# A change to a kernel

A Trainium2 kernel in Tile for eight cores. Each change is traced through the code before it is run; then its result is given, and at the end why.

## The inputs

From the reference program:

~~~python
D_MODEL = 2048
BATCH = 1
SEQ = 256
DEPTH = 1
CHUNK = 64
N_META = 16
ATT_HEADS = 16
ATT_HEAD_DIM = 128
ATT_WIDTH = ATT_HEADS * ATT_HEAD_DIM
CONV_WIDTH = D_MODEL
CONV_GROUPS = 16
CONV_K = 3
Q_BLOCK = 128
EPS = 1e-6
_IN_SIZES = (ATT_WIDTH, ATT_WIDTH, ATT_WIDTH, ATT_HEADS, ATT_WIDTH,
             CONV_WIDTH, CONV_WIDTH, CONV_WIDTH, CONV_WIDTH, D_MODEL, D_MODEL)
N_IN = 4 * ATT_WIDTH + ATT_HEADS + 4 * CONV_WIDTH + 2 * D_MODEL
kernel_name = "fox_shortconv_gated_hybrid_block"
_drawn_inputs = setup_float32
def setup_float32(seed: int = 0) -> dict:
    key = jax.random.key(0)
    ks = jax.random.split(key, 11)
    f32 = jnp.float32
    x = jax.random.normal(ks[0], (BATCH, SEQ, D_MODEL), f32)
    meta_tokens = jax.random.normal(ks[1], (N_META, D_MODEL), f32)
    norm_gain = 1.0 + 0.01 * jax.random.normal(ks[2], (DEPTH, D_MODEL), f32)
    w_in = jax.random.normal(ks[3], (DEPTH, D_MODEL, N_IN), f32) * D_MODEL ** -0.5
    b_f = (jnp.linspace(1.0, 6.0, ATT_HEADS, dtype=f32)[None, :]
           + 0.1 * jax.random.normal(ks[4], (DEPTH, ATT_HEADS), f32))
    conv_w = jax.random.normal(ks[5], (DEPTH, CONV_K, CONV_WIDTH), f32) * CONV_K ** -0.5
    w_att_o = jax.random.normal(ks[6], (DEPTH, ATT_WIDTH, D_MODEL), f32) * ATT_WIDTH ** -0.5
    w_conv_o = jax.random.normal(ks[7], (DEPTH, CONV_WIDTH, D_MODEL), f32) * CONV_WIDTH ** -0.5
    w_out = jax.random.normal(ks[8], (DEPTH, D_MODEL, D_MODEL), f32) * D_MODEL ** -0.5
    final_gain = 1.0 + 0.01 * jax.random.normal(ks[9], (D_MODEL,), f32)
    return {"x": x, "meta_tokens": meta_tokens, "norm_gain": norm_gain, "w_in": w_in,
            "b_f": b_f, "conv_w": conv_w, "w_att_o": w_att_o, "w_conv_o": w_conv_o,
            "w_out": w_out, "final_gain": final_gain}
def setup_float32(seed=0):
    import zlib
    import numpy as np
    out = dict(_drawn_inputs(seed))
    spreads = {}
    factors = {}
    for name, (base, spread) in spreads.items():
        noise = np.random.default_rng([zlib.crc32(name.encode()), seed]).standard_normal(out[name].shape)
        drawn = base * np.exp(spread * noise) if base else spread * noise
        out[name] = __import__('jax').numpy.asarray(drawn.astype(out[name].dtype))
    for name, factor in factors.items():
        out[name] = (out[name] * factor).astype(out[name].dtype)
    return out
def setup_inputs():
    return {k: jnp.asarray(v).astype(jnp.bfloat16) for k, v in setup_float32(0).items()}
~~~

## The kernel

This version passes the check below.

~~~python
import concourse.bass as bass
from concourse import mybir
from concourse.replica_groups import get_cc_xor_peer_info
from concourse.masks import make_causal_mask, make_identity
AF = mybir.ActivationFunctionType
ALU = mybir.AluOpType
BF = mybir.dt.bfloat16
F32 = mybir.dt.float32
AX = mybir.AxisListType
D = 2048
KB = 16
NM = 16
L = 256
T = NM + L
EPS = 1e-6
OFF = dict(q=0, k=2048, v=4096, f=6144, z=6160, u=8208, gb=10256, gc=12304, zc=14352, ma=16400, mc=18448)
def input_shard_spec():
    r8 = ("core_a", "core_b", "hbm")
    return {
        "b_f": (None, r8),
        "conv_w": (None, None, r8),
        "w_att_o": (None, None, r8),
        "w_conv_o": (None, None, r8),
    }
def kernel(tc, ins, outs):
    nc = tc.nc
    out = outs[0]
    with (
        tc.sbuf_pool(name="const", bufs=1) as cp,
        tc.sbuf_pool(name="wts", bufs=1) as wp,
        tc.sbuf_pool(name="act", bufs=1) as ap_,
        tc.sbuf_pool(name="tmp", bufs=2) as tp,
        tc.tile_pool(name="dram", bufs=1, space=bass.MemoryType.DRAM) as dp,
        tc.psum_pool(name="psp", bufs=4) as psp,
        tc.psum_pool(name="psa", bufs=2) as psa,
        tc.psum_pool(name="pst", bufs=2) as pst,
    ):
        with tc.manual_schedule():
            _body(tc, nc, ins, out, cp, wp, ap_, tp, dp, psp, psa, pst)
def _body(tc, nc, ins, out, cp, wp, ap_, tp, dp, psp, psa, pst):
    ALL = [list(range(8))]
    PIECES = [(0, 128), (128, 64), (192, 64)]
    TOK = [(0, NM), (NM, 128), (NM + 128, 128)]
    x = ins["x"]
    xr = ap_.tile([128, 2, D], BF, name="xr")
    mr = ap_.tile([128, 2, 128], BF, name="mr")
    gc_rows = cp.tile([16, 128], BF, name="gc_rows")
    def load_x(eng, c):
        s = bass.ts(c, 512)
        eng.dma_start(out=xr[:, :, s], in_=x[0, :, s].rearrange("(t p) d -> p t d", p=128))
    load_x(nc.sync, 0)
    pid = nc.sync.partition_id()
    nc.scalar.dma_start(out=gc_rows[:], in_=ins["norm_gain"][0].rearrange("(a b) -> a b", b=128))
    load_x(nc.scalar, 1)
    nc.scalar.preload_act_table_set("natural_log_exp_and_others")
    warm = cp.tile([128, 512], BF, name="warm", tag="sqjB")
    nc.vector.memset(warm[:], 0.0)
    wps = psa.tile([128, 512], F32, name="att")
    for i in range(5):
        nc.tensor.matmul(wps[:], lhsT=warm[:, 0:128], rhs=warm[:], start=True, stop=True)
    ident = cp.tile([128, 128], BF, name="ident")
    make_identity(nc, ident[:])
    bfb = cp.tile([128, 2], BF, name="bfb")
    fgb = cp.tile([128, 128], BF, name="fgb")
    fgw = cp.tile([128, 256], BF, name="fgw")
    cw_cols = cp.tile([128, 6], BF, name="cw_cols")
    vs = [None] + [ap_.tile([128, 256], BF, name=f"v{i}") for i in (1, 2)]
    vmeta = ap_.tile([128, 4, 128], BF, name="vmeta")
    nc.gpsimd.memset(vmeta[:], 0.0)
    pmeta = ap_.tile([128, 4, 32], BF, name="pmeta")
    nc.gpsimd.memset(pmeta[:], 0.0)
    mm = cp.tile([128, T], BF, name="mm")
    nc.vector.memset(mm[:, 0 : NM + 128], 0.0)
    make_causal_mask(nc, mm[:, NM + 128 : T], mask_val=-1e30)
    bm = [cp.tile([128, T + NM + 128], F32, name=f"bm{h}") for h in range(2)]
    onesr = cp.tile([2, T], F32, name="onesr")
    nc.vector.memset(onesr[:], 1.0)
    msx = cp.tile([128, 3], F32, name="msx")
    nc.vector.memset(msx[:], 1.0)
    ssx = cp.tile([128, 2, 4], F32, name="ssx")
    ssr = cp.tile([128, 2], F32, name="ssr")
    mhalf = cp.tile([128, 3], F32, name="mhalf")
    nc.vector.memset(mhalf[:], -0.5)
    epst = cp.tile([128, 1], F32, name="epst")
    nc.vector.memset(epst[:], EPS)
    fl = cp.tile([128, 3, 2], F32, name="fl")
    nc.vector.memset(fl[:], 0.0)
    nlp = cp.tile([128, 3, 128], BF, name="nlp")
    nc.vector.memset(nlp[:], 0.0)
    cb = cp.tile([128, T], BF, name="cb")
    nc.vector.memset(cb[:], 0.0)
    identf = cp.tile([128, 128], F32, name="identf")
    nc.vector.tensor_copy(out=identf[:], in_=ident[:])
    selv = cp.tile([128, 2], F32, name="selv")
    nc.vector.tensor_tensor(out=selv[:], in0=ident[:, 0:2], in1=ident[:, 32:34], op=ALU.add)
    nc.vector.tensor_tensor(out=selv[:], in0=selv[:], in1=ident[:, 64:66], op=ALU.add)
    sel = [cp.tile([128, 128], BF, name=f"sel{h}") for h in range(2)]
    for h in range(2):
        nc.vector.tensor_copy(out=sel[h][:], in_=selv[:, h : h + 1].to_broadcast([128, 128]))
    mself = cp.tile([128, NM], F32, name="mself")
    nc.vector.tensor_reduce(out=mself[:], in_=identf[:].rearrange("p (k t) -> p t k", k=8), op=ALU.add, axis=AX.X)
    msel = cp.tile([128, 8, NM], BF, name="msel")
    nc.vector.tensor_copy(out=msel[:], in_=mself[:].unsqueeze(1).to_broadcast([128, 8, NM]))
    onesb = cp.tile([128, 128], BF, name="onesb")
    nc.vector.memset(onesb[:], 1.0)
    W = {}
    win = ins["w_in"][0].rearrange("(k p) n -> p k n", p=128)
    issued = []
    def wdma(out_, in_):
        d = nc.sync.dma_start(out=out_, in_=in_)
        if len(issued) >= 3:
            tc.add_manual_dep(d.ins, issued[-3].ins.name, mybir.DependencyInfo(mybir.DependencyClass.Sync, mybir.DependencyReason.DATA), reason="weight stream depth")
        issued.append(d)
    def wtile(key, h):
        if key not in W:
            n = 258 if key == "v" else 256
            W[key] = [wp.tile([128, 8, n], BF, name=f"w_{key}{i}") for i in range(2)]
        return W[key][h]
    def load_w(key, h):
        t = wtile(key, h)
        wdma(t[:, :, 0:256], win[:, 8 * h : 8 * h + 8, bass.ds(pid * 256 + OFF[key], 256)])
        if key == "v":
            with nc.allow_non_contiguous_dma(reason="two forget columns"):
                wdma(t[:, :, 256:258], win[:, 8 * h : 8 * h + 8, bass.ds(pid * 2 + OFF["f"], 2)])
    def load_o(key, src):
        v = src[0].rearrange("(k p) n -> p k n", p=128)
        for h in range(2):
            wdma(wtile(key, h)[:], v[:, 8 * h : 8 * h + 8, :])
    def load_4(key, c):
        es = bass.ds(4 * (c % 2), 4)
        return nc.sync.dma_start(out=wtile(key, c // 2)[:, es, :], in_=win[:, bass.ts(c, 4), bass.ds(pid * 256 + OFF[key], 256)])
    for c in range(4):
        load_4("q", c)
        if c < 2:
            load_x(nc.sync, c + 2)
    for h in range(2):
        nc.sync.dma_start(out=mr[:, h, :], in_=ins["meta_tokens"][:, bass.ts(h, 1024)].rearrange("t (k c) -> k t c", k=8))
    for c in range(4):
        issued.append(load_4("k", c))
    for key in ("u", "gc", "v", "z", "gb", "zc", "ma", "mc"):
        for h in range(2):
            load_w(key, h)
        if key == "gc":
            with nc.allow_non_contiguous_dma(reason="six taps a channel"):
                nc.sync.dma_start(out=cw_cols[:], in_=ins["conv_w"][0].rearrange("j (a p) -> p (j a)", p=128))
        if key == "v":
            nc.sync.dma_start(out=bfb[:], in_=ins["b_f"][0:1, :].to_broadcast([128, 2]))
    for h in range(2):
        nc.sync.dma_start(out=fgw[:, bass.ts(h, 128)], in_=ins["final_gain"][bass.ds(pid * 128 + 1024 * h, 128)].unsqueeze(0).to_broadcast([128, 128]))
        nc.sync.dma_start(out=fgb[64 * h : 64 * h + 64, :], in_=ins["final_gain"][bass.ds(pid * 128 + 1024 * h, 128)].unsqueeze(0).to_broadcast([64, 128]))
    load_o("co", ins["w_conv_o"])
    load_o("ao", ins["w_att_o"])
    vo = ins["w_out"][0].rearrange("(k p) n -> p k n", p=128)
    def load_wo(h, g, after=None):
        wdma(wtile("wo", h)[:, :, bass.ts(g, 128)], vo[:, 8 * h : 8 * h + 8, bass.ds(pid * 128 + 1024 * g, 128)])
        if after is not None:
            tc.add_manual_dep(issued[-1].ins, after.ins.name, mybir.DependencyInfo(mybir.DependencyClass.Sync, mybir.DependencyReason.DATA), reason="exchange first")
    xres0 = ap_.tile([128, 2, 128], BF, name="xres0")
    xres1 = ap_.tile([128, 2, 128], BF, name="xres1")
    for g in range(2):
        nc.sync.dma_start(out=xres0[:, g, :], in_=x[0, 0:128, bass.ds(pid * 128 + 1024 * g, 128)])
        nc.sync.dma_start(out=xres1[:, g, :], in_=x[0, 128:256, bass.ds(pid * 128 + 1024 * g, 128)])
    def wk(key, kb):
        return W[key][kb // 8][:, kb % 8, :]
    gps = pst.tile([128, 16], BF, name="tr")
    nc.tensor.transpose(gps[:], gc_rows[:], ident[0:16, 0:16])
    gv = cp.tile([128, 16], F32, name="gv")
    nc.vector.tensor_copy(out=gv[:], in_=gps[:])
    hT = ap_.tile([128, KB, T], BF, name="hT")
    def meta_t():
        ps = psa.tile([128, 2, 128], BF, name="att")
        for h in range(2):
            nc.tensor.transpose(ps[:, h, :], mr[:, h, :], ident[:])
        for h in range(2):
            ks = bass.ts(h, 8)
            nc.vector.tensor_tensor(out=hT[:, ks, 0:NM], in0=ps[:, h, :].rearrange("p (k t) -> p k t", k=8), in1=gv[:, ks].unsqueeze(2).to_broadcast([128, 8, NM]), op=ALU.mult)
    def x_t(kp):
        pool, nm_ = (psp, "proj") if kp < 2 else (pst, "tr")
        ps = pool.tile([128, 2, L], BF, name=nm_)
        for e in range(2):
            c = bass.ts(2 * kp + e, 128)
            nc.tensor.transpose(ps[:, e, 0:128], xr[:, 0, c], ident[:])
            nc.tensor.transpose(ps[:, e, 128:L], xr[:, 1, c], ident[:])
        if kp % 2 == 0:
            nc.vector.tensor_tensor(out=hT[:, 2 * kp : 2 * kp + 2, NM:T], in0=ps[:], in1=gv[:, 2 * kp : 2 * kp + 2].unsqueeze(2).to_broadcast([128, 2, L]), op=ALU.mult)
        else:
            for e in range(2):
                kb = 2 * kp + e
                if kb == 15:
                    nc.vector.tensor_scalar(out=hT[:, kb, NM:T], in0=ps[:, e, :], scalar1=gv[:, kb : kb + 1], scalar2=None, op0=ALU.mult)
                else:
                    nc.scalar.activation(hT[:, kb, NM:T], ps[:, e, :], AF.Copy, scale=gv[:, kb : kb + 1])
    def proj(key, j, lo, n, within=None, at=8):
        ps = psp.tile([128, n], F32, name="proj")
        for kb in range(KB):
            if kb == at and within is not None:
                within()
            nc.tensor.matmul(ps[:], lhsT=wk(key, kb)[:, bass.ts(j, 128)], rhs=hT[:, kb, lo : lo + n], start=(kb == 0), stop=(kb == KB - 1))
        return ps
    def own(n, nm, bufs):
        return tp.tile([128, n], F32, name=nm, tag=nm, bufs=bufs)
    def f32t(n, nm):
        return tp.tile([128, n], F32, name=nm, tag="f32t", bufs=8)
    qk = [("q", 0, NM, L), ("q", 1, NM, L), ("k", 0, 0, T), ("k", 1, 0, T)]
    qkp = {}
    def qk_part(i, lo_, hi_):
        key, j, lo, n = qk[i]
        if i not in qkp:
            qkp[i] = psp.tile([128, n], F32, name="proj")
        ps = qkp[i]
        for kb in range(lo_, hi_):
            nc.tensor.matmul(ps[:], lhsT=wk(key, kb)[:, bass.ts(j, 128)], rhs=hT[:, kb, lo : lo + n], start=(kb == 0), stop=(kb == KB - 1))
    def q_pair(kb):
        for i in range(2):
            qk_part(i, kb, kb + 2)
    junk_t = [cp.tile([128, 512], BF, name="sqjA"), cp.tile([128, 256], BF, name="sqjC"), cp.tile([128, 512], BF, name="sqjB")]
    def x_sq(row, c):
        xs = xr[:, row, bass.ts(c, 512)]
        if row == 0:
            nc.scalar.activation(junk_t[0][:], xs, AF.Square, accum_out=ssx[:, 0, c : c + 1])
        else:
            nc.vector.scalar_tensor_tensor(out=junk_t[2][:], in0=xs, scalar=1.0, in1=xs, op0=ALU.mult, op1=ALU.mult, accum_out=ssx[:, 1, c : c + 1])
    for kp in range(4):
        x_t(kp)
    x_sq(0, 0)
    x_sq(1, 0)
    x_sq(1, 1)
    for c in range(4):
        q_pair(4 * c)
        if c == 3:
            meta_t()
        q_pair(4 * c + 2)
        if c < 2:
            x_t(2 * c + 4)
            x_t(2 * c + 5)
            x_sq(0, c + 1)
            x_sq(1, c + 2)
            if c == 1:
                x_sq(0, 3)
    ssp = cp.tile([128, 1], F32, name="ssp")
    mrf = mr[:].rearrange("p h c -> p (h c)")
    nc.vector.scalar_tensor_tensor(out=junk_t[1][:], in0=mrf, scalar=1.0, in1=mrf, op0=ALU.mult, op1=ALU.mult, accum_out=ssp[:])
    qk_part(2, 0, 4)
    sph = cp.tile([128, 2], BF, name="sph")
    nc.vector.tensor_copy(out=sph[:, 0:1], in_=ssp[:])
    nc.vector.tensor_tensor(out=sph[:, 1:2], in0=ssp[:], in1=sph[:, 0:1], op=ALU.subtract)
    qk_part(3, 0, 2)
    mps = psa.tile([128, 1], F32, name="att")
    for e in range(2):
        nc.tensor.matmul(mps[:], lhsT=msel[:].rearrange("p k t -> p (k t)"), rhs=sph[:, e : e + 1], start=(e == 0), stop=(e == 1))
    qk_part(3, 2, 4)
    for i in (2, 3):
        qk_part(i, 4, 8)
    bps = psa.tile([128, T], F32, name="att")
    qk_part(2, 8, 16)
    dgh, dgl = {}, {}
    nc.vector.tensor_reduce(out=ssr[:], in_=ssx[:], op=ALU.add, axis=AX.X)
    nc.vector.tensor_scalar(out=msx[:, 1:3], in0=ssr[:], scalar1=1.0 / D, scalar2=EPS, op0=ALU.mult, op1=ALU.add)
    nc.vector.tensor_scalar(out=msx[0:NM, 0:1], in0=mps[0:NM, :], scalar1=1.0 / D, scalar2=EPS, op0=ALU.mult, op1=ALU.add)
    rsx = cp.tile([128, 3], F32, name="rsx")
    nc.gpsimd.tensor_tensor(out=rsx[:], in0=msx[:], in1=mhalf[:], op=ALU.pow)
    rs = {i: rsx[0 : TOK[i][1], i : i + 1] for i in range(3)}
    for i in (0, 1, 2):
        n = TOK[i][1]
        dgh[i] = cp.tile([128, n], BF, name=f"dgh{i}")
        nc.vector.tensor_scalar(out=dgh[i][:], in0=ident[:, 0:n], scalar1=rsx[:, i : i + 1], scalar2=None, op0=ALU.mult)
    for i in (0, 1, 2):
        n = TOK[i][1]
        dgl[i] = cp.tile([128, n], BF, name=f"dgl{i}")
        nc.vector.scalar_tensor_tensor(out=dgl[i][:], in0=ident[:, 0:n], scalar=rsx[:, i : i + 1], in1=dgh[i][:], op0=ALU.mult, op1=ALU.subtract)
    for b in range(3):
        o_, n_ = TOK[b]
        nc.tensor.matmul(bps[:, o_ : o_ + n_], lhsT=onesb[:], rhs=dgh[b][:], start=True, stop=False)
        nc.tensor.matmul(bps[:, o_ : o_ + n_], lhsT=onesb[:], rhs=dgl[b][:], start=False, stop=True)
    qk_part(3, 8, 16)
    rsb = cp.tile([128, T], F32, name="rsb")
    nc.vector.tensor_copy(out=rsb[:], in_=bps[:])
    qT = ap_.tile([128, 2, L], BF, name="qT")
    kT = ap_.tile([128, 2, T], BF, name="kT")
    for j in range(2):
        nc.vector.scalar_tensor_tensor(out=qT[:, j, :], in0=qkp[j][:], scalar=128.0 ** -0.5, in1=rsb[:, NM:T], op0=ALU.mult, op1=ALU.mult)
    for j in range(2):
        nc.vector.tensor_tensor(out=kT[:, j, :], in0=qkp[2 + j][:], in1=rsb[:], op=ALU.mult)
    rsb2 = cp.tile([128, T], F32, name="rsb2")
    nc.vector.tensor_tensor(out=rsb2[:], in0=rsb[:], in1=rsb[:], op=ALU.mult)
    t1s = {}
    def conv_u(j):
        pu = proj("u", j, NM - 2, L + 2)
        t1s[j] = own(L + 2, "t1", 2)
        nc.vector.tensor_tensor(out=t1s[j][:], in0=pu[:], in1=rsb2[:, NM - 2 : T], op=ALU.mult)
    conv_u(0)
    conv_u(1)
    def v_forget():
        for i in (0, 1, 2):
            o_, n = TOK[i]
            ps = psp.tile([128, 258], F32, name="proj")
            if i == 0:
                for kk in range(4):
                    for g in range(4):
                        kb = 4 * g + kk
                        nc.tensor.matmul(ps[32 * g : 32 * g + NM, :], lhsT=hT[:, kb, 0:NM], rhs=wk("v", kb), start=(kk == 0), stop=(kk == 3))
                src = tp.tile([NM, 258], F32, name="vm", tag="f32t", bufs=8)
                nc.vector.tensor_copy(out=src[:], in_=ps[0:NM, :])
                for g in range(1, 4):
                    nxt = tp.tile([NM, 258], F32, name="vm", tag="f32t", bufs=8)
                    nc.vector.tensor_tensor(out=nxt[:], in0=ps[32 * g : 32 * g + NM, :], in1=src[:], op=ALU.add)
                    src = nxt
            else:
                for kb in range(KB):
                    nc.tensor.matmul(ps[:], lhsT=hT[:, kb, o_ : o_ + n], rhs=wk("v", kb), start=(kb == 0), stop=(kb == KB - 1))
                src = ps
            nc.vector.scalar_tensor_tensor(out=fl[0:n, i, :], in0=src[:, 256:258], scalar=rs[i], in1=bfb[0:n, :], op0=ALU.mult, op1=ALU.add)
            if i == 0:
                vm = src
            else:
                nc.scalar.activation(vs[i][0:n, :], src[:, 0:256], AF.Copy, scale=rs[i])
        ab = cp.tile([128, 6], F32, name="ab")
        flf = fl[:].rearrange("p a b -> p (a b)")
        nc.vector.scalar_tensor_tensor(out=ab[:], in0=flf, scalar=-1.0, in1=flf, op0=ALU.mult, op1=ALU.min)
        ex = cp.tile([128, 6], F32, name="ex")
        nc.scalar.activation(ex[:], ab[:], AF.Exp)
        lnv = cp.tile([128, 6], F32, name="lnv")
        nc.scalar.activation(lnv[:], ex[:], AF.Ln, bias=1.0)
        for r in range(4):
            nc.scalar.activation(vmeta[32 * r : 32 * r + NM, r, :], vm[:, bass.ts(r // 2, 128)], AF.Copy, scale=rs[0])
        mx = cp.tile([128, 6], F32, name="mx")
        nc.vector.tensor_scalar(out=mx[:], in0=flf, scalar1=-1.0, scalar2=0.0, op0=ALU.mult, op1=ALU.max)
        nl = cp.tile([128, 3, 2], F32, name="nl")
        nc.vector.tensor_tensor(out=nl[:].rearrange("p a b -> p (a b)"), in0=mx[:], in1=lnv[:], op=ALU.add)
        for lo, hi, n in ((0, 1, NM), (1, 3, 128)):
            nc.vector.tensor_copy(out=nlp[0:n, lo:hi, 0:2], in_=nl[0:n, lo:hi, :])
            nc.vector.tensor_tensor(out=nlp[0:n, lo:hi, 32:34], in0=nl[0:n, lo:hi, :], in1=nlp[0:n, lo:hi, 0:2], op=ALU.subtract)
    a_mine = ap_.tile([128, 2, L], BF, name="a_mine")
    c_mine = ap_.tile([128, 2, L], BF, name="c_mine")
    a_all = ap_.tile([128, 8, 2, L], BF, name="a_all", tag="xr")
    c_all = ap_.tile([128, 8, 2, L], BF, name="c_all")
    m_mine = [ap_.tile([128, 2, n], BF, name=f"m_mine{i}") for i, (_, n) in enumerate(PIECES)]
    m_all = [wp.tile([128, 8, 2, n], BF, name=f"m_all{i}", tag=f"w_{('k0', 'k1', 'v0')[i]}") for i, (_, n) in enumerate(PIECES)]
    o_all = [ap_.tile([128, 8, 65 + i // 2], F32, name=f"o_all{i}") for i in range(4)]
    o_mine = [t[:, 0, :] for t in o_all]
    for i in range(4):
        nc.gpsimd.memset(o_all[i][:, 1:8, :], 0.0)
    with tc.collective(
        replica_groups=ALL,
        shared_outs=[a_all[:], c_all[:]] + [t[:] for t in m_all] + [t[:, 1:8, :] for t in o_all],
        sems=8,
    ) as cc:
        def gather(slot, every, mine, pat):
            inc = cc.remote_dma_broadcast_einops(every, mine, remote_sem=cc.sems[slot], repeat=pat)
            cc.wait_inc(cc.sems[slot], inc, acquire=[every])
        cwv = cp.tile([128, 6], F32, name="cwv")
        nc.vector.tensor_copy(out=cwv[:], in_=cw_cols[:])
        acc4 = {}
        cus = {}
        def conv_cu(j, pg):
            cu = f32t(L + 2, "cu")
            nc.vector.tensor_tensor(out=cu[:], in0=pg[:], in1=t1s[j][:], op=ALU.mult)
            cus[j] = cu
        def conv_taps(j):
            cu = cus[j]
            cw = [cwv[:, 2 * i + j : 2 * i + j + 1] for i in range(3)]
            a1 = f32t(L, "a1")
            nc.scalar.activation(a1[:], cu[:, 0:L], AF.Copy, scale=cw[0])
            a2 = f32t(L, "a2")
            nc.vector.scalar_tensor_tensor(out=a2[:], in0=cu[:, 1 : L + 1], scalar=cw[1], in1=a1[:], op0=ALU.mult, op1=ALU.add)
            a3 = f32t(L, "a3")
            nc.vector.scalar_tensor_tensor(out=a3[:], in0=cu[:, 2 : L + 2], scalar=cw[2], in1=a2[:], op0=ALU.mult, op1=ALU.add)
            acc4[j] = own(L, "a4", 2)
            nc.gpsimd.tensor_tensor(out=acc4[j][:], in0=a3[:], in1=rsb[:, NM:T], op=ALU.mult)
        bias, sps, pns, sbs, nms, pes, sms = {}, {}, {}, {}, {}, {}, {}
        def att_cum():
            cum = pst.tile([128, T], F32, name="tr")
            for i in range(3):
                o_, n = TOK[i]
                nc.tensor.matmul(cum[:, o_ : o_ + n], lhsT=nlp[:, i, :], rhs=ident[:, 0:n], start=True, stop=True)
            c0 = tp.tile([2, T], F32, name="c0", tag="f32t", bufs=8)
            nc.vector.tensor_copy(out=c0[:], in_=cum[32:34, :])
            c1 = tp.tile([2, T], F32, name="c1", tag="f32t", bufs=8)
            cr = tp.tile([2, T], F32, name="cr", tag="f32t", bufs=8)
            nc.vector.tensor_tensor(out=cr[:], in0=cum[0:2, :], in1=c0[:], op=ALU.add)
            nc.vector.tensor_tensor_scan(out=c1[:], data0=onesr[:], data1=cr[:], initial=0.0, op0=ALU.mult, op1=ALU.add)
            nc.vector.tensor_copy(out=cb[0:2, :], in_=c1[:])
            c2 = tp.tile([2, T], F32, name="c2", tag="f32t", bufs=8)
            nc.vector.tensor_tensor(out=c2[:], in0=c1[:], in1=cb[0:2, :], op=ALU.subtract)
            nc.vector.tensor_copy(out=cb[32:34, :], in_=c2[:])
            nc.vector.tensor_tensor(out=cb[64:66, :], in0=c2[:], in1=cb[32:34, :], op=ALU.subtract)
        bcs = {}
        def att_bias():
            for h in range(2):
                bcs[h] = pst.tile([128, T], F32, name="tr")
                nc.tensor.matmul(bcs[h][:], lhsT=sel[h][:], rhs=cb[:], start=True, stop=True)
        def att_bias_mask(h):
            nc.vector.tensor_tensor(out=bm[h][:, 0 : NM + 128], in0=bcs[h][:, 0 : NM + 128], in1=mm[:, 128:T], op=ALU.add)
            nc.vector.tensor_tensor(out=bm[h][:, NM + 128 :], in0=bcs[h][:], in1=mm[:], op=ALU.add)
        def att_s(h, qt):
            kn = NM + 128 * (qt + 1)
            s = psa.tile([128, T], F32, name="att")
            nc.tensor.matmul(s[:, 0:kn], lhsT=qT[:, h, bass.ts(qt, 128)], rhs=kT[:, h, 0:kn], start=True, stop=True)
            sps[h, qt] = s
        def att_sm1(h, qt):
            kn = NM + 128 * (qt + 1)
            s = sps[h, qt]
            nm = tp.tile([128, 1], F32, name="nm")
            lo = 0 if qt == 0 else NM + 128
            t = tp.tile([128, T], F32, name="t")
            nc.vector.tensor_tensor_reduce(out=t[:, 0:kn], in0=s[:, 0:kn], in1=bm[h][:, lo : lo + kn], scale=-1.0, scalar=3.0e38, op0=ALU.add, op1=ALU.min, accum_out=nm[:])
            p = tp.tile([128, T], BF, name="p")
            sm = tp.tile([128, 1], F32, name="sm")
            nc.scalar.activation(p[:, 0:kn], t[:, 0:kn], AF.Exp, bias=nm[:], scale=-1.0, accum_out=sm[:])
            pes[h, qt], sms[h, qt] = p, sm
        def att_sm2(h, qt):
            kn = NM + 128 * (qt + 1)
            ri = tp.tile([128, 1], F32, name="ri")
            nc.vector.reciprocal(out=ri[:], in_=sms[h, qt][:])
            pn = ap_.tile([128, T], BF, name=f"pn{h}{qt}")
            nc.vector.tensor_scalar(out=pn[:, NM:kn], in0=pes[h, qt][:, NM:kn], scalar1=ri[:], scalar2=None, op0=ALU.mult)
            nc.vector.tensor_scalar(out=pmeta[:, 2 * h + qt, 0:NM], in0=pes[h, qt][:, 0:NM], scalar1=ri[:], scalar2=None, op0=ALU.mult)
            pns[h, qt] = pn
        pTs, adone = {}, {}
        def att_t(h, qt):
            nk = qt + 1
            tps = pst.tile([128, 2, 128], BF, name="tr")
            for i in range(nk):
                nc.tensor.transpose(tps[:, i, :], pns[h, qt][:, TOK[i + 1][0] : TOK[i + 1][0] + 128], ident[:])
            pT = tp.tile([128, 2, 128], BF, name="pT", bufs=4)
            nc.vector.tensor_copy(out=pT[:, 0:nk, :], in_=tps[:, 0:nk, :])
            pTs[h, qt] = pT
        def att_tm():
            tps = psa.tile([128, 128], BF, name="att")
            nc.tensor.transpose(tps[:], pmeta[:].rearrange("p r c -> p (r c)"), ident[:])
            pT = ap_.tile([128, 128], BF, name="pTm")
            nc.vector.tensor_copy(out=pT[:], in_=tps[:])
            pTs["meta"] = pT
        def att_pv(h, gz):
            ops = psa.tile([128, 256], F32, name="att")
            for qt in range(2):
                for i in range(1, qt + 2):
                    nc.tensor.matmul(ops[:, bass.ts(qt, 128)], lhsT=vs[i][:, bass.ts(h, 128)], rhs=pTs[h, qt][:, i - 1, :], start=(i == 1), stop=False)
                nc.tensor.matmul(ops[:, bass.ts(qt, 128)], lhsT=vmeta[:, 2 * h + qt, :], rhs=pTs["meta"][:], start=False, stop=True)
            adone[h] = nc.vector.tensor_tensor(out=a_mine[:, h, :], in0=ops[:], in1=gz[:], op=ALU.mult)
        def evac_z(ps):
            zs = own(L, "zs", 4)
            nc.vector.tensor_tensor(out=zs[:], in0=ps[:], in1=rsb[:, NM:T], op=ALU.mult)
            return zs
        def silu(zs):
            sg = f32t(L, "sg")
            nc.scalar.activation(sg[:], zs[:], AF.Sigmoid)
            gz = own(L, "gz", 2)
            nc.vector.tensor_tensor(out=gz[:], in0=zs[:], in1=sg[:], op=ALU.mult)
            return gz
        def conv_out(j, pb):
            o5 = own(L, "o5", 2)
            nc.vector.tensor_tensor(out=o5[:], in0=pb[:], in1=acc4[j][:], op=ALU.mult)
            return o5
        for j in range(2):
            conv_cu(j, proj("gc", j, NM - 2, L + 2))
            conv_taps(j)
        v_forget()
        zs0 = evac_z(proj("z", 0, NM, L))
        zs1 = evac_z(proj("z", 1, NM, L, att_cum, 2))
        pb0 = proj("gb", 0, NM, L)
        att_bias()
        for h in range(2):
            att_bias_mask(h)
        o5 = [conv_out(0, pb0)]
        for qt in range(2):
            att_s(0, qt)
        for qt in range(2):
            att_sm1(0, qt)
        pb1 = proj("gb", 1, NM, L)
        for qt in range(2):
            att_sm2(0, qt)
        o5.append(conv_out(1, pb1))
        for qt in range(2):
            att_s(1, qt)
        for qt in range(2):
            att_sm1(1, qt)
        pzc0 = proj("zc", 0, NM, L)
        for qt in range(2):
            att_sm2(1, qt)
        zsc0 = evac_z(pzc0)
        for qt in range(2):
            att_t(0, qt)
        pzc1 = proj("zc", 1, NM, L, att_tm)
        gz0 = silu(zs0)
        cdone = []
        def c_out(j, gz):
            cdone.append(nc.vector.tensor_tensor(out=c_mine[:, j, :], in0=o5[j][:], in1=gz[:], op=ALU.mult))
        gzc = silu(zsc0)
        c_out(0, gzc)
        for qt in range(2):
            att_t(1, qt)
        gz1 = silu(zs1)
        att_pv(0, gz0)
        c_out(1, silu(evac_z(pzc1)))
        gather(1, c_all[:], c_mine[:], "R p j t -> S p R j t")
        sgm = {}
        sg_all = cp.tile([128, 4, L], F32, name="sg_all", tag="sqjA")
        for key in ("ma", "mc"):
            for j in range(2):
                ps = proj(key, j, NM, L)
                if (key, j) == ("ma", 0):
                    att_pv(1, gz1)
                    gather(0, a_all[:], a_mine[:], "R p j t -> S p R j t")
                zs = evac_z(ps)
                sg = sg_all[:, 2 * (key == "mc") + j, :]
                nc.scalar.activation(sg, zs[:], AF.Sigmoid)
                sgm[key, j] = sg
                if (key, j) == ("ma", 0):
                    load_wo(0, 0, adone[1])
                    load_wo(1, 0)
                    load_wo(0, 1)
        nc.scalar.preload_act_table_set("sqrt_and_others")
        def branch(key, every, j, o_, n):
            ps = psp.tile([128, n], F32, name="proj")
            for kb in range(KB):
                nc.tensor.matmul(ps[:], lhsT=wk(key, kb)[:, bass.ts(j, 128)], rhs=every[:, kb // 2, kb % 2, o_ : o_ + n], start=(kb == 0), stop=(kb == KB - 1))
            return ps
        mdone = {}
        def merge(i):
            o_, n = PIECES[i]
            ycs = []
            for j in range(2):
                yc = branch("co", c_all, j, o_, n)
                y1 = tp.tile([128, n], F32, name="y1", tag="y1", bufs=4)
                nc.vector.tensor_tensor(out=y1[:], in0=yc[:], in1=sgm["mc", j][:, o_ : o_ + n], op=ALU.mult)
                ycs.append(y1)
            for j in range(2):
                ya = branch("ao", a_all, j, o_, n)
                y2 = tp.tile([128, n], F32, name="y2", tag="y2")
                nc.vector.tensor_tensor(out=y2[:], in0=ya[:], in1=sgm["ma", j][:, o_ : o_ + n], op=ALU.mult)
                mdone[i] = nc.vector.tensor_tensor(out=m_mine[i][:, j, :], in0=ycs[j][:], in1=y2[:], op=ALU.add)
            gather(2 + i, m_all[i][:], m_mine[i][:], "R p j t -> S p R j t")
        def outp_mm(i):
            if i == 0:
                ps = []
                for g in range(2):
                    pg = psp.tile([128, 128], F32, name="proj")
                    nc.tensor.matmul(pg[:], lhsT=ident[:], rhs=xres0[:, g, :], start=True, stop=False)
                    for kb in range(KB):
                        nc.tensor.matmul(pg[:], lhsT=m_all[0][:, kb // 2, kb % 2, :], rhs=wk("wo", kb)[:, bass.ts(g, 128)], start=False, stop=(kb == KB - 1))
                    ps.append(pg)
            else:
                ps = psp.tile([128, 128], F32, name="proj")
                for g in range(2):
                    nc.tensor.matmul(ps[64 * g : 64 * g + 64, :], lhsT=ident[:, bass.ts(i - 1, 64)], rhs=xres1[:, g, :], start=True, stop=False)
                for kb in range(KB):
                    for g in range(2):
                        nc.tensor.matmul(ps[64 * g : 64 * g + 64, :], lhsT=m_all[i][:, kb // 2, kb % 2, :], rhs=wk("wo", kb)[:, bass.ts(g, 128)], start=False, stop=(kb == KB - 1))
            return ps
        def outp_evac(i, ps):
            for g in range(2 if i == 0 else 1):
                pg = ps[g] if i == 0 else ps
                gain = fgw[:, bass.ts(g, 128)] if i == 0 else fgb[:]
                o = o_mine[g if i == 0 else i + 1]
                junk = tp.tile([128, 128], F32, name="rj", tag="rj")
                nc.scalar.activation(junk[:], pg[:], AF.Square, scale=D ** -0.5, accum_out=o[:, 64:65])
                nc.vector.tensor_tensor(out=o[:, 0:64].bitcast(BF), in0=pg[:], in1=gain, op=ALU.mult)
                if i:
                    nc.scalar.activation(o[64:128, 65:66], o[0:64, 64:65], AF.Copy)
                    nc.vector.tensor_copy(out=o[0:64, 65:66], in_=o[64:128, 64:65])
        def outp(i):
            outp_evac(i, outp_mm(i))
        OSEM = (5, 5, 6, 7)
        def send_out(which):
            for arm in tc.SwitchCoreId([mybir.EngineType.Pool]):
                rank = arm.logical % 8
                base = arm.logical - rank
                total = 0
                for r in range(1, 8):
                    total += bin(get_cc_xor_peer_info(base + r, r, node_id_4=arm.node_id_4).peer_dma_mask).count("1")
                for i in which:
                    if rank:
                        to = get_cc_xor_peer_info(arm.logical, rank, node_id_4=arm.node_id_4)
                        cc.remote_dma(o_all[i][:, rank, :], o_mine[i], remote_sem=cc.sems[OSEM[i]], pid=to.peer_pid, routing_id=to.peer_routing_id, dma_engine_mask=to.peer_dma_mask)
                if not rank:
                    for sem in sorted({OSEM[i] for i in which}):
                        share = [i for i in which if OSEM[i] == sem]
                        cc.wait_inc(cc.sems[sem], total * len(share), acquire=[o_all[i][:, 1:8, :] for i in share])
        fos, rfs, fsq = {}, {}, {}
        def norm_s(i):
            st = tp.tile([128, 1], F32, name="st")
            sj = tp.tile([128, 8], F32, name=f"sj{i}")
            a, b = (o_all[0][:, :, 64], o_all[1][:, :, 64]) if i == 0 else (o_all[i + 1][:, :, 64], o_all[i + 1][:, :, 65])
            nc.vector.tensor_tensor_reduce(out=sj[:], in0=a, in1=b, scale=1.0, scalar=0.0, op0=ALU.add, op1=ALU.add, accum_out=st[:])
            fsq[i] = tp.tile([128, 1], F32, name=f"fsq{i}")
            nc.scalar.activation(fsq[i][:], st[:], AF.Sqrt, bias=epst[:])
        def norm_r(i):
            rfs[i] = tp.tile([128, 1], F32, name=f"rf{i}")
            nc.vector.reciprocal(out=rfs[i][:], in_=fsq[i][:])
        def norm_f(i, h, lo, n, eng):
            if i not in fos:
                fos[i] = ap_.tile([128, 2048 if i == 0 else 1024], BF, name=f"fo{i}", **(dict(tag="xr") if i == 0 else {}))
            src = o_all[h if i == 0 else i + 1][:, lo : lo + n, 0:64].bitcast(BF)
            base = 1024 * h + 128 * lo
            fo3 = fos[i][:, base : base + 128 * n].rearrange("p (r c) -> p r c", c=128)
            if eng is nc.vector:
                nc.vector.tensor_scalar(out=fo3, in0=src, scalar1=rfs[i][:], scalar2=None, op0=ALU.mult)
            else:
                nc.scalar.activation(fo3, src, AF.Copy, scale=rfs[i][:])
        def store(i, h, lo, n):
            o_, t = PIECES[i]
            base = 1024 * h + 128 * lo
            if i == 0:
                dst = out[0, 0:128, base : base + 128 * n]
            else:
                dst = out[0, o_ : o_ + t, :].rearrange("t (h c) -> h t c", h=2)[:, :, base : base + 128 * n]
            nc.sync.dma_start(out=dst, in_=fos[i][:, base : base + 128 * n])
        merge(0)
        load_wo(1, 1, mdone[0])
        merge(1)
        merge(2)
        outp(0)
        send_out((0, 1))
        outp(1)
        ps2 = outp_mm(2)
        norm_s(0)
        norm_r(0)
        outp_evac(2, ps2)
        send_out((2, 3))
        norm_f(0, 0, 0, 6, nc.vector)
        norm_f(0, 0, 6, 2, nc.scalar)
        store(0, 0, 0, 8)
        norm_f(0, 1, 0, 2, nc.scalar)
        norm_s(1)
        norm_f(0, 1, 2, 6, nc.vector)
        store(0, 1, 0, 8)
        norm_r(1)
        norm_f(1, 0, 6, 2, nc.scalar)
        norm_f(1, 0, 0, 6, nc.vector)
        store(1, 0, 0, 8)
        norm_s(2)
        norm_r(2)
        norm_f(2, 0, 0, 6, nc.vector)
        store(2, 0, 0, 6)
        norm_f(2, 0, 6, 2, nc.vector)
        store(2, 0, 6, 2)
~~~

## The check

Each version is built for the chip and then run in the instruction-level simulator with its race detector on. The run must end, and the outputs must be finite and agree with the reference within bounds. A version can fail by a data race, a semaphore race, a deadlock, NaN or inf, wrong values, a read of memory that it has not written, or a refusal by the build. The simulator fills memory that was never written with NaN and refuses most reads of bytes that still belong to an earlier tile. Tile gives a tile its slot at its first write; tiles of one tag take their slots in the order in which the code first writes them, while other ready work may be reordered; a deadlock over slots is found when the kernel is built. The race detector takes semaphore waits and drains, with what follows from them, as order. Queue order serves between TensorE's matmuls and transposes, except in the row-tile case below; on another engine it does not order a compute instruction's write after an earlier compute instruction's read, whatever the distance. It also counts as data races, when nothing orders them, two engines on one PSUM bank and 32-partition quadrant, reads included; two matmuls from different row tiles of one tiling mode into one bank and quadrant; and two Pool instructions in which different Q7 cores both read or both write the same 16 partitions, the cores being counted from each operand's start partition. A wait on an engine's compute instruction covers its earlier compute instructions. Most reads of SBUF or PSUM bytes last written under another tensor's name are refused, padding included.

## Change 1, to the kernel above

~~~diff
--- before.py
+++ after.py
@@ -343,7 +343,7 @@
     with tc.collective(
         replica_groups=ALL,
         shared_outs=[a_all[:], c_all[:]] + [t[:] for t in m_all] + [t[:, 1:8, :] for t in o_all],
-        sems=8,
+        sems=6,
     ) as cc:
         def gather(slot, every, mine, pat):
             inc = cc.remote_dma_broadcast_einops(every, mine, remote_sem=cc.sems[slot], repeat=pat)
@@ -561,7 +561,7 @@
                     nc.vector.tensor_copy(out=o[0:64, 65:66], in_=o[64:128, 64:65])
         def outp(i):
             outp_evac(i, outp_mm(i))
-        OSEM = (5, 5, 6, 7)
+        OSEM = (0, 0, 1, 5)
         def send_out(which):
             for arm in tc.SwitchCoreId([mybir.EngineType.Pool]):
                 rank = arm.logical % 8
~~~

### Trace

1. Hunk 1: `sems=8` becomes `sems=6`, so the collective owns `cc.sems[0]` to `cc.sems[5]`. Hunk 2: `OSEM` goes from (5, 5, 6, 7) to (0, 0, 1, 5). The final sends of `o_all[0]` and `o_all[1]` now count on semaphore 0, `o_all[2]` on 1 and `o_all[3]` on 5. No buffer, PSUM bank, pool tag or shape changes.

2. Is any index past the new list? The gathers use `gather(1, c_all...)`, `gather(0, a_all...)` and `gather(2 + i, ...)` with i = 0, 1, 2, which gives 0 to 4. `cc.sems[OSEM[i]]` reaches 0, 1 and 5. The highest index is 5 of 6 entries, so none is out of range, and semaphore 5 has one user only.

3. Who increments semaphore 0? First, each core's broadcast of `a_mine` with `remote_sem=cc.sems[0]`. Later, on rank 0 only, come the sends of ranks 1 to 7 for i = 0 and i = 1. The receiver is rank 0 because `get_cc_xor_peer_info(arm.logical, rank, ...)` gives logical xor rank = base. Ranks 1 to 7 receive no second round, and for them `if not rank` skips the wait.

4. Who waits on it? `cc.wait_inc(cc.sems[slot], inc, acquire=[every])` in the gather, then in the rank 0 arm `cc.wait_inc(cc.sems[sem], total * len(share), ...)`. With which = (0, 1), the set has one element, 0; share = [0, 1], and the amount is total * 2, equal to the two sends of seven peers. With which = (2, 3), the set is {1, 5}: two waits of total * 1 each, sorted 1 then 5. The amounts match the sends.

5. Does the second wait begin from the first one's level? If the amount were an absolute threshold, the gather's increments would count toward it. The call takes an increment, as its name and the use of the returned `inc` show, so a second call reads as previous level plus amount. The body of the call is not printed; that is the one open point.

6. Can an output send of a fast peer meet rank 0's first wait on semaphore 0 while some core's `a_mine` is still missing? A peer calls `send_out((0, 1))` after `outp(0)`, whose matmuls read `m_all[0][:, kb // 2, kb % 2, :]` for kb = 0 to 15, all eight sources. That read follows the peer's full wait on semaphore 2, which includes rank 0's broadcast of `m_mine[0]`. Rank 0 writes `m_mine[0]` from `y2`, from `branch("ao", a_all, ...)`, which reads `a_all` behind rank 0's wait on semaphore 0. The chain is: rank 0's wait, matmul, merge, broadcast, peer's wait on 2, peer's output, peer's send. Each link is a semaphore wait or a data dependence, so the second-round increments come after the first wait has passed.

7. The same for semaphore 1: its first round is `c_all`, read in `merge(0)` by `branch("co", c_all, ...)`. The `o_all[2]` send comes from `outp_evac(2, ps2)`, where `outp_mm(2)` reads `m_all[2]`, gathered on 4 from every core, rank 0 included. In `merge` the `ycs` products feed `m_mine`, so rank 0's wait on 1 precedes that too.

8. Could two waves within the second round mix? Sends 0 and 1 share a semaphore, with one wait covering the sum; both tiles are acquired by it, and `norm_s(0)` reads both afterwards. A partial count opens nothing. The Trainium skill's DMA page warns that transfers in flight on one semaphore may fill each other's count; here no wait asks for less than everything issued so far.

9. Does anything clear a semaphore between rounds? No printed line does so inside the collective. Order on Pool also stays: `send_out((0, 1))` stands after the gathers in a manual schedule, so its wait needs no later send of its own core. Peers 1 to 7 do not wait on rank 0 after the merge gathers, so no cycle forms.

10. Weighing: the riskiest access is rank 0's second wait on semaphores 0 and 1, and it is closed by the `m_all` gather chain from rank 0's own `m_mine`. What remains is whether the detector carries that cross-core order and how the call counts a second round; a semaphore race would be the likely failure. The forecast is a pass.

Verdict before the run: it passes the check (chance of passing: 77 in 100).

### Result

The version passed the check.

## Why change 1 passed

A near version failed with a semaphore race:

~~~text
concourse.bass_interp.WorkerRaceCondition: Worker process crashed during simulation: 1 (exit code 1)
Worker 1 raised bass_rust.SemaphoreRace: core 3 (I-2321) increments semaphore 103:collective_2_88 from 16 to 32 and is ordered neither after PE (I-8190)'s wait for it >= 16 nor after core 0 (I-1052) (incremented it to 2), core 3 (I-1052) (incremented it to 4), core 6 (I-1052) (incremented it to 6), core 5 (I-1052) (incremented it to 8), core 7 (I-1052) (incremented it to 10), core 4 (I-1052) (incremented it to 12), core 2 (I-1052) (incremented it to 14), core 1 (I-1052) (incremented it to 16), which that wait counted: on hardware it may land first and be what that wait saw instead.
~~~

From that version to this one:

~~~diff
--- before.py
+++ after.py
@@ -344,5 +344,5 @@
         replica_groups=ALL,
         shared_outs=[a_all[:], c_all[:]] + [t[:] for t in m_all] + [t[:, 1:8, :] for t in o_all],
-        sems=5,
+        sems=6,
     ) as cc:
         def gather(slot, every, mine, pat):
@@ -562,5 +562,5 @@
         def outp(i):
             outp_evac(i, outp_mm(i))
-        OSEM = (0, 0, 1, 2)
+        OSEM = (0, 0, 1, 5)
         def send_out(which):
             for arm in tc.SwitchCoreId([mybir.EngineType.Pool]):
~~~

The weakest place is the second round on slots 0 and 1: rank 0's peers add to a semaphore, and each addition must be ordered after rank 0's first-round wait on it or after all the increments which that wait counted. Two lines keep it right. `branch("co", c_all, j, o_, n)` and `branch("ao", a_all, j, o_, n)` make rank 0's PE wait for slots 1 and 0 before any `m_mine` exists. Every output send depends on a `m_all` gather containing rank 0's `m_mine`. So each second-round increment follows both first waits.

Slot 2 lacks that property. Its wait is met where `outp_mm(0)` reads `m_all[0]`, and `outp(0)` stands after `merge(1)` and `merge(2)`. Rank 0 can broadcast `m_mine[2]` without having waited on slot 2. A peer can then finish `outp_mm(2)` and send `o_all[3]`.

With `OSEM = (0, 0, 1, 2)` the near run reported this: core 3's increment "from 16 to 32" on `collective_2_88` is ordered neither after PE (I-8190)'s wait for 16 nor after the increments which that wait counted. The message names no tensor, but the only send that the repair moves is that of `o_all[3]`, off slot 2, and only rank 0 receives it; so the pair is that send against rank 0's `m_all[0]` read. `sems=6` with 5 as the last entry gives that send a slot no gather uses.

The rule, from the message: a later increment must be ordered after the earlier wait or all the increments it counted.

On a chip. No chip run of this version is shown, and a pass in the simulator leaves that open.

The trace in hindsight. Step 6 decided it, following rank 0's wait through `m_mine[0]` to each peer's send.

Step 7 is false in "The `o_all[2]` send comes from `outp_evac(2, ps2)`": `o_mine[g if i == 0 else i + 1]` makes it `outp(1)`, reading `m_all[1]`, gathered on slot 3. `outp_evac(2, ps2)` fills `o_all[3]`, sent on slot 5. The conclusion survives, because `m_mine[1]` also reads `c_all`.

Step 5 rested on the unprinted body of `wait_inc`: the call declares a further gain of the semaphore, so a second call adds to the first. By default it runs nothing on Pool, where step 9 places its wait; the later reads and writes of the `acquire=` buffers wait, such as the PE's reads of `a_all` and `c_all`. The pass settles step 10's doubt whether the detector carries the cross-core chain. Step 2 noted slot 5's single user, but no step said why slot 2 could not have served.

To carry over. When a collective semaphore is reused for a later round of remote sends, check that each sender's data depends on something the receiver produced after its own earlier wait on that same slot, or that the send is ordered after all the increments which that wait counted. A gather that the receiver feeds before making that wait gives no order after the wait.
